# A change to a kernel

A Trainium2 kernel in raw Bass. Each change is traced through the code before it is run; then its result is given, and at the end why.

## The inputs

From the reference program:

~~~python
D_MODEL = 1024
BATCH = 1
SEQ = 2048
DEPTH = 2
DEC_BATCH = 8
DEC_SEQ = 1
PAST_LEN = 16384
PAGE_SIZE = 128
MIX_WIDTH = D_MODEL
GLA_WIDTH = MIX_WIDTH // 2
RET_WIDTH = MIX_WIDTH - GLA_WIDTH
GLA_HEADS = 4
GLA_DV = GLA_WIDTH // GLA_HEADS
GLA_DK = GLA_DV // 2
GLA_RANK = 16
GLA_GATE_TAU = 16.0
RET_HEADS = 4
RET_DV = RET_WIDTH // RET_HEADS
RET_DK = RET_DV // 2
IN_COLS = (2 * GLA_HEADS * GLA_DK + 2 * GLA_WIDTH + GLA_RANK
           + 2 * RET_HEADS * RET_DK + 2 * RET_WIDTH)
CHUNK = 64
ROPE_BASE = 10000.0
EPS = 1e-6
GN_EPS = 1e-5
kernel_name = 'hymba_gla_retnet_hybrid_step'
F32 = jnp.float32
_drawn_inputs = setup_inputs
def setup_inputs(seed: int = 0) -> dict:
    key = jax.random.key(seed)
    ks = jax.random.split(key, 14)
    nrm = jax.random.normal
    return {
        'x_prompt': nrm(ks[0], (BATCH, SEQ, D_MODEL), F32),
        'x_sample': nrm(ks[1], (DEC_BATCH, DEC_SEQ, D_MODEL), F32),
        'state_gla': nrm(ks[2], (DEPTH, DEC_BATCH, GLA_HEADS, GLA_DK, GLA_DV), F32),
        'state_ret': nrm(ks[3], (DEPTH, DEC_BATCH, RET_HEADS, RET_DK, RET_DV), F32),
        'norm_w': 1.0 + 0.05 * nrm(ks[4], (DEPTH, D_MODEL), F32),
        'w_in': nrm(ks[5], (DEPTH, D_MODEL, IN_COLS), F32) * D_MODEL ** -0.5,
        'gla_w2': nrm(ks[6], (DEPTH, GLA_RANK, GLA_HEADS * GLA_DK), F32) * GLA_RANK ** -0.5,
        'gla_b': 0.1 * nrm(ks[7], (DEPTH, GLA_HEADS * GLA_DK), F32),
        'gla_norm_w': 1.0 + 0.05 * nrm(ks[8], (DEPTH, GLA_DV), F32),
        'ret_norm_w': 1.0 + 0.05 * nrm(ks[9], (DEPTH, RET_WIDTH), F32),
        'ret_norm_b': 0.02 * nrm(ks[10], (DEPTH, RET_WIDTH), F32),
        'w_out': nrm(ks[11], (DEPTH, MIX_WIDTH, D_MODEL), F32) * MIX_WIDTH ** -0.5,
        'final_norm_w': 1.0 + 0.05 * nrm(ks[12], (D_MODEL,), F32),
    }
def setup_inputs(seed=0):
    import zlib
    import numpy as np
    out = dict(_drawn_inputs(seed))
    spreads = {}
    factors = {'ret_norm_b': 5.104}
    for name, (base, spread) in spreads.items():
        noise = np.random.default_rng([zlib.crc32(name.encode()), seed]).standard_normal(out[name].shape)
        drawn = base * np.exp(spread * noise) if base else spread * noise
        out[name] = __import__('jax').numpy.asarray(drawn.astype(out[name].dtype))
    for name, factor in factors.items():
        out[name] = (out[name] * factor).astype(out[name].dtype)
    return out
~~~

## The kernel

This version passes the check below. Parts that the changes do not touch are left out, as marked.

~~~python
import itertools
from contextlib import ExitStack
import numpy as np
import concourse.bass as bass
from concourse import mybir
D, SEQ, DEPTH, DECB, PAST = 1024, 2048, 2, 8, 16384
HEADS, DK, DV, RANK = 4, 64, 128, 16
EPS, GN_EPS, TAU, ROPE_BASE = 1e-6, 1e-5, 16.0, 10000.0
TOK = 128
BLK = 512
TPB = BLK // TOK
NBLK = SEQ // BLK
KT = D // 128
GATE = KT * RANK
# ... lines 15 to 19 left out
HALVES = 2 * (SLOTS - 1)
# ... lines 21 to 25 left out
V_X0, V_X1, V_MS, V_NV, V_LAST = 26, 27, 31, 32, 34
MID = TOK // 2 - 1
class Count:
    def __init__(self, sem, per, base=0):
        self.sem, self.per, self.base = sem, per, base
    def at(self, n, k):
        return n * self.per + (self.base + k)
def build(nc, d):
# ... lines 34 to 36 left out
    with ctx:
# ... lines 38 to 44 left out
        xn = sb("xn", [128, TPB, D])
        h_hi = sb("h_hi", [128, KT, BLK], f32r)
        h_lo = sb("h_lo", [128, KT, BLK], f32r)
        m_hi = sb("m_hi", [128, KT, BLK], f32r)
        m_lo = sb("m_lo", [128, KT, BLK], f32r)
# ... lines 50 to 56 left out
        k_t = region[:, 8192:9216].rearrange("p (i n) -> p i n", i=2)
        rope = sb("rope", [128, 2, BLK])
        ex = sb("ex", [128, 2, 2, BLK])
        fin_w = ex[:, 0, :, :].rearrange("p a n -> p (a n)")
        em = sb("em", [128, TPB, 2, 2])
        cc = sb("cc", [128, 2, TPB])
        spare = sb("spare", [128, 32])
# ... lines 64 to 70 stand in the diff
        s_ret = sb("s_ret", [128, 256])
        s_gla = sb("s_gla", [128, 256])
        s_mid = sb("s_mid", [128, 256])
        bns = sb("bns", [128, 2, HEADS, 6])
        agg = sb("agg", [128, 2, HEADS, 2])
        msq = sb("msq", [128, 2, HEADS])
# ... lines 77 to 86 left out
        gmask = sb("gmask", [128, TOK], u8)
        rmask = sb("rmask", [128, HEADS * TOK])
        kdec = sb("kdec", [128, HEADS])
        qdec = sb("qdec", [128, 2, TOK])
        small = sb("small", [128, 16])
        half = sb("half", [128, 24])
        nw = sb("nw", [128, KT])
        par = sb("par", [128, 17])
        parh = sb("parh", [128, 9])
        w2b = sb("w2b", [128, 256])
        wg = sb("wg", [128, KT, 32])
        bias_row = sb("bias_row", [128, 1])
# ... lines 99 to 107 left out
        hs = sb("hs", [128, KT, 32])
        ms = sb("ms", [128, KT, 32])
# ... lines 110 to 121 left out
        bank = [ctx.enter_context(nc.psum_tensor(f"bank{i}", [128, 512], f32)) for i in range(8)]
        P, ATT, OB, ST, X = bank[0:4], bank[4], bank[5], bank[6], bank[7]
        SC = (ATT[:, 0:256], OB[:, 0:256])
        OUT = (ATT[:, 256:512], OB[:, 256:512])
# ... lines 126 to 134 left out
        gate_x, cum_b = Count(sem("gate_x"), 2), Count(sem("cum_b"), 2)
# ... lines 136 to 138 left out
        lr_sb, gate_l, ex_sb, em_sb, ex_one = Count(sem("lr_sb"), 1), Count(sem("gate_l"), 6), Count(sem("ex_sb"), 4), Count(sem("em_sb"), 2), Count(sem("ex_one"), 2)
        k_raw, v_sb, g_tanh, o_sb = Count(sem("k_raw"), 2), Count(sem("v_sb"), 8), Count(sem("g_tanh"), 8), Count(sem("o_sb"), 8)
        m_aff, mhi_sb, hhi_sb, h_sb = Count(sem("m_aff"), 4), Count(sem("mhi_sb"), 8), Count(sem("hhi_sb"), 8), Count(sem("h_sb"), 8)
        la_sb, q_raw, rope_st, qk_gla = Count(sem("la_sb"), 2), Count(sem("q_raw"), 2), Count(sem("rope_st"), 16), Count(sem("qk_gla"), 4)
# ... lines 143 to 149 left out
        s_v = Count(sem("s_v"), V_LAST, base=V_LAST - V_X1)
# ... lines 151 to 156 left out
        columns = itertools.cycle(range(30))
# ... lines 158 to 169 left out
        def in_decode(h):
            kind, j = h // HALVES % NBLK, h % HALVES // 2 + 1
            return kind == 0 and j <= 24 or kind == 1 and j > 24
        def load_half(act, h):
# ... lines 174 to 180 left out
            elif h >= STAGES:
# ... lines 182 to 185 left out
        def split_hi(act, h):
# ... lines 187 to 191 left out
            c = slice(512 * (h % 2), 512 * (h % 2) + 512)
            nc.scalar.activation(w_hi[:, h // 2 % RING, c], stage(h), ACT.Copy).then_inc(hi_done, 1)
        def split_lo(pool, h):
# ... lines 195 to 197 left out
            r, c = h // 2 % RING, slice(512 * (h % 2), 512 * (h % 2) + 512)
            pool.tensor_tensor(w_lo[:, r, c], stage(h), w_hi[:, r, c].bitcast(f32), ALU.subtract).then_inc(lo_done, 1)
# ... lines 200 to 207 left out
        def tile_stats(vec, buf, t, halves=(0, 1)):
# ... lines 209 to 221 left out
        def next_stats(vec, m, first=False):
            if not first:
                vec.wait_ge(x_in.sem, x_in.at(m, 64))
            for t in range(TPB):
                if first:
                    vec.wait_ge(x_first[t], 16)
                i = tile_stats(vec, xn, t)
            i.then_inc(xstat.sem, 1)
            mean_square(vec, xstat, m)
        def next_norm(vec, m):
            vec.wait_ge(rstd_x.sem, rstd_x.at(m, 1))
            for t in range(TPB):
                i = vec.tensor_scalar(xn[:, t, :], xn[:, t, :], xrs[:, t:t + 1], None, ALU.mult)
            i.then_inc(xn_sb.sem, 1)
        def next_hi(act, m, k):
# ... lines 237 to 239 left out
            h4 = xn[:, :, 128 * k:128 * k + 128]
            nc.scalar.activation(h4, (X if k % 2 == 0 else ATT)[:, :].rearrange("p (t n) -> p t n", t=TPB), ACT.Copy, scale=nw[:, k:k + 1]).then_inc(h_sb.sem, 1)
            act.wait_ge(h_sb.sem, h_sb.at(m, k + 1))
            nc.scalar.activation(h_hi[:, k, :].rearrange("p (t n) -> p t n", t=TPB), h4, ACT.Copy).then_inc(hhi_sb.sem, 1)
        def next_lo(vec, m, k):
            vec.wait_ge(hhi_sb.sem, hhi_sb.at(m, k + 1))
            p4 = [a[:, k, :].rearrange("p (t n) -> p t n", t=TPB) for a in (h_lo, h_hi)]
            vec.tensor_tensor(p4[0], xn[:, :, 128 * k:128 * k + 128], p4[1].bitcast(f32), ALU.subtract).then_inc(hlo_sb.sem, 1)
        def next_transpose(pe, m, k):
            if k == 0:
                pe.wait_ge(xn_sb.sem, xn_sb.at(m, 1))
            dst = X if k % 2 == 0 else ATT
            if k >= 2:
                pe.wait_ge(h_sb.sem, h_sb.at(m, k - 1))
            for t in range(TPB):
                i = pe.transpose(dst[:, TOK * t:TOK * t + TOK], xn[:, t, 128 * k:128 * k + 128], ident[:, :])
# ... lines 256 to 258 left out
        def _(sp):
            def window(n, w):
                sp.wait_ge(slot_used, n * SLOTS + (w + RING))
            def load_next(m, t):
# ... lines 263 to 265 left out
                c = m % NBLK * BLK + t * TOK
                sp.dma_start(xn[:, t, :], src[c:c + TOK, :]).then_inc(x_in.sem if m > 0 else x_first[t], 16)
            def load_nw(m):
                sp.dma_start(nw[:, :], d["nw_all"][m, :, :]).then_inc(nw_in.sem, 16)
            def store_out(n, t):
                l, b = n // NBLK, n % NBLK
                rows = slice(b * BLK + t * TOK, b * BLK + t * TOK + TOK)
# ... lines 273 to 281 left out
            def load_par(l):
                sp.dma_start(par[:, :], d["par"][l, :, :]).then_inc(par_in, 16)
                sp.dma_start(w2b[:, :], d["w2b"][l, :, :]).then_inc(par_in, 16)
                sp.dma_start(wg[:, :, :], d["wg"][l, :, :, :]).then_inc(par_in, 16)
# ... lines 286 to 303 left out
            for dst, name in ((ident, "ident"), (xs, "x_sample"), (cum, "cum"), (rmask, "rmask"), (kdec, "kdec"), (qdec, "qdec"),
                              (small, "small"), (gsum, "gsum"), (fin4, "fin4"), (bias_row, "bias_row")):
                sp.dma_start(dst[:], d[name]).then_inc(const_in, 16)
            load_par(0)
            for n in range(DEPTH * NBLK):
# ... lines 309 to 312 left out
                for w in range(20):
# ... lines 314 to 324 left out
                    if b == 1:
# ... lines 326 to 331 left out
                        if w == 9:
                            sp.wait_ge(s_v.sem, s_v.at(l, V_SS[0]))
# ... lines 334 to 338 left out
                        if w == 19:
                            sp.wait_ge(s_v.sem, s_v.at(l, V_SS[1]))
# ... lines 341 to 343 left out
                if b == NBLK - 1 and l < DEPTH - 1:
                    sp.wait_ge(gate_x.sem, gate_x.at(n, 2))
                    sp.wait_ge(s_v.sem, s_v.at(l, V_LAST))
# ... lines 347 to 349 left out
                if b == 1:
                    sp.wait_ge(s_v.sem, s_v.at(l, V_SS[1]))
                for t in range(TPB):
                    window(n, 25 + t)
                    sp.dma_start(y_t[:, t, :], src[b * BLK + t * TOK:b * BLK + t * TOK + TOK, :]).then_inc(res_in.sem, 16)
# ... lines 355 to 364 left out
                if n == (DEPTH - 1) * NBLK + 2:
                    sp.wait_ge(s_v.sem, s_v.at(l, V_LAST))
# ... lines 367 to 376 left out
        def _(pool):
# ... lines 378 to 382 left out
            for c, (s, credit) in enumerate(((slot_used, RING), (stored.sem, 16), (y_add.sem, 8), (st_saved, 32))):
                pool.memset(tmp[:, 0, c:c + 1], 0.0).then_inc(s, credit)
            pool.wait_ge(sets, 5)
            def rsqrt(dst, src, s):
                pool.tensor_tensor(dst, src, half[0:dst.shape[0], 0:dst.shape[-1]], ALU.pow).then_inc(s, 1)
            def final_weight(n, i):
                b, t, c = n % NBLK, 2 + i // 2, slice(512 * (i % 2), 512 * (i % 2) + 512)
# ... lines 390 to 394 left out
            pool.wait_ge(s_v.sem, s_v.at(0, V_NV - V_LAST))
# ... lines 396 to 398 left out
            for l in range(DEPTH):
                def body(l, n, kind):
                    for w in range(SLOTS):
# ... lines 402 to 406 left out
                        if w == 16 and n % NBLK == 2:
                            pool.wait_ge(s_v.sem, s_v.at(l, V_NV))
# ... lines 409 to 417 left out
                        if w in (15, 20) and kind == 1:
                            pool.wait_ge(s_v.sem, s_v.at(l, V_SV[w // 20]))
                            rsqrt(ors[:, :], ovar[:, :], s_p.sem)
                        if 15 <= w < 19:
# ... lines 422 to 424 left out
                                pool.tensor_tensor(m_lo[:, g:g + 4, TOK * t:TOK * t + TOK], tmp[:, t % 2, :].rearrange("p (h n) -> p h n", h=4),
                                                   m_hi[:, g:g + 4, TOK * t:TOK * t + TOK].bitcast(f32), ALU.subtract).then_inc(mlo_sb.sem, 1)
# ... lines 427 to 433 left out
        def _(pe):
            pe.wait_ge(const_in, 160)
            def sample_sum(l):
                pe.wait_ge(s_v.sem, s_v.at(l, V_MS - V_LAST))
                if l > 0:
                    pe.wait_ge(o_sb.sem, o_sb.at((l - 1) * NBLK + 2, 4))
                pe.matmul((ATT if l > 0 else ST)[:, 0:2], gsum[:, :], sms[:, :], start=True, stop=True).then_inc(xsum_ps.sem, 1)
            sample_sum(0)
            for k in range(KT):
                next_transpose(pe, 0, k)
            for l in range(DEPTH):
                def body(l, n, kind):
                    def hT_slot0():
                        pe.wait_ge(hlo_sb.sem, hlo_sb.at(n, 8))
                        if n == 0:
                            sample_transposed(l)
# ... lines 450 to 457 stand in the diff
                            for k in range(KT):
                                i = pe.matmul(X[0:32, 128:136], wg[:, k, :], hs[:, k, 0:8], start=(k == 0), stop=(k == KT - 1))
                            i.then_inc(lrs_ps.sem, 1)
                    def sample_transposed(l):
                        pe.wait_ge(s_v.sem, s_v.at(l, 0))
                        for c in range(2):
                            i = pe.transpose(ST[:, 128 * c:128 * c + 128], xsn[:, 128 * c:128 * c + 128], ident[:, :])
                        i.then_inc(xs_t.sem, 1)
                    def unit_slot(u, s):
# ... lines 467 to 470 left out
                        for q in range(4):
# ... lines 472 to 475 left out
                            for kk in range(2):
# ... lines 477 to 480 left out
                                if natural:
                                    cols = slice(512 * kk, 512 * kk + 512)
                                    tile = slice(TOK * q, TOK * q + TOK)
                                    prods = [(a_hi[:, k, tile], w_hi[:, r, cols]), (a_hi[:, k, tile], w_lo[:, r, cols]), (a_lo[:, k, tile], w_hi[:, r, cols])]
                                else:
                                    cols = slice(512 * kk + 128 * q, 512 * kk + 128 * q + 128)
# ... lines 487 to 492 left out
                        if kind == 0 and u < 6:
# ... lines 494 to 499 left out
                        if kind == 1 and u >= 6:
                            if u == 6 and s == 0:
                                pe.wait_ge(s_v.sem, s_v.at(l, V_MIX))
                                pe.wait_ge(o_sb.sem, o_sb.at(n, 8))
                            if u == 7 and s == 0:
                                pe.wait_ge(s_v.sem, s_v.at(l, V_X0))
                            for kk in range(2):
                                k = (2 * s + kk + 4) % 8
                                for c in range(4):
                                    i = pe.matmul(OB[32 * c:32 * c + 32, 0:128], ms[:, k, :], stage(first + kk)[:, 128 * c:128 * c + 128],
                                                  start=(s == 0 and kk == 0), stop=(s == 3 and kk == 1))
                        i.then_inc(slot_used, 1)
                    def free_sample_bank(u):
                        if u == 1:
                            pe.wait_ge(z_sb.sem, z_sb.at(l, 1))
                        elif u == 2:
                            pe.wait_ge(kn_sb.sem, kn_sb.at(n, 2))
                        elif u == 3:
                            pe.wait_ge(sret_sb.sem, sret_sb.at(n, 4))
                        elif u == 4:
                            pe.wait_ge(z_sb.sem, z_sb.at(l, 4))
                        elif u == 5:
                            pe.wait_ge(kn_sb.sem, kn_sb.at(n, 4))
                    def z_transposed(dst, u):
                        pe.wait_ge(z_sb.sem, z_sb.at(l, u + 1))
                        pe.transpose(dst, z_u, ident[:, :]).then_inc(zt_ps.sem, 1)
                    def sample_outputs(g):
# ... lines 527 to 530 left out
                        pe.wait_ge(s_v.sem, s_v.at(l, V_SS[g]))
# ... lines 532 to 536 left out
                    def sample_outputs_t(g):
                        pe.wait_ge(s_v.sem, s_v.at(l, V_SN[g]))
                        pe.wait_ge(kn_sb.sem, kn_sb.at(n, 4)) if g else pe.wait_ge(o_sb.sem, o_sb.at(n, 4))
                        for c in range(4):
                            i = pe.transpose((ATT, X)[g][:, 128 * c:128 * c + 128], o_d[:, 128 * c:128 * c + 128], ident[:, :])
                        i.then_inc(ot_ps.sem, 1)
                    def sample_work(w):
                        if kind == 0:
                            if w == 2:
                                pe.wait_ge(lrs_sb.sem, lrs_sb.at(l, 1))
                                for q in range(2):
                                    i = pe.matmul(X[:, 144 + 8 * q:152 + 8 * q], w2b[0:32, 128 * q:128 * q + 128], lr_s[:, :], start=True, stop=True)
# ... lines 549 to 551 left out
                            if w == 13:
                                pe.wait_ge(o_sb.sem, o_sb.at(n, 4))
                                z_transposed(ATT[:, 0:128], 2)
                            if w == 17:
                                pe.wait_ge(zt_sb.sem, zt_sb.at(l, 2))
                                z_transposed(ATT[:, 0:128], 3)
                            if w == 25:
                                pe.wait_ge(o_sb.sem, o_sb.at(n, 8))
                                z_transposed(ATT[:, 0:128], 5)
                        if kind == 1:
# ... lines 562 to 570 left out
                    def free_bank(u, q):
                        if u == 0:
                            pe.wait_ge(y_add.sem, n * 8 + (4 + q + 1))
                        elif u == 1:
                            pe.wait_ge(q_raw.sem, q_raw.at(n, q + 1)) if q < 2 else pe.wait_ge(k_raw.sem, k_raw.at(n, q - 1))
                        elif u == 2:
                            pe.wait_ge(v_sb.sem, v_sb.at(n, q + 1))
                        elif u == 3:
                            pe.wait_ge(g_silu.sem, g_silu.at(n, q + 1))
                        elif u == 4:
                            pe.wait_ge(qk_gla.sem, qk_gla.at(n, q + 1))
                        elif u == 5:
                            pe.wait_ge(v_sb.sem, v_sb.at(n, 4 + q + 1))
                        elif u == 6:
# ... lines 585 to 587 left out
                    def keys_natural(g):
                        if g == 0:
                            pe.wait_ge(rope_st.sem, rope_st.at(n, 8))
                            pe.wait_ge(em_sb.sem, em_sb.at(n, 1))
                            if kind == 0:
                                pe.wait_ge(zt_sb.sem, zt_sb.at(l, 1))
                        else:
# ... lines 595 to 597 left out
                            if kind == 0:
                                pe.wait_ge(zt_sb.sem, zt_sb.at(l, 3))
                            if kind == 1:
                                pe.wait_ge(s_v.sem, s_v.at(l, V_SO[0]))
                        for t in range(TPB):
                            for p in range(2):
                                c = 256 * (t % 2) + 128 * p
                                i = pe.transpose((X, ATT)[t // 2][:, c:c + 128], k_t[:, p, TOK * t:TOK * t + TOK], ident[:, :])
                            if t % 2 == 1:
                                i.then_inc(kn_ps.sem, 1)
                    def scores(g, t):
                        tile = slice(TOK * t, TOK * t + TOK)
# ... lines 610 to 616 left out
                        for p in range(2):
                            for hh in range(2):
                                r = slice(64 * hh, 64 * hh + 64)
                                i = pe.matmul(SC[hh][:, 128 * p:128 * p + 128], k_t[r, p, tile], q_t[r, p, tile], start=True, stop=True)
                        i.then_inc(att_ps.sem, 1)
                    def outputs(g, t):
                        tile = slice(TOK * t, TOK * t + TOK)
# ... lines 624 to 626 left out
                        if t == 0 and kind == 0:
# ... lines 628 to 635 left out
                        for p in range(2):
                            for hh in range(2):
                                h, c = 2 * p + hh, slice(128 * p, 128 * p + 128)
                                pe.matmul(OUT[hh][:, c], a[:, h, :], v_n[:, t, 128 * h:128 * h + 128], start=(p == 0), stop=False, skip_group_check=True)
                        for p in range(2):
                            for hh in range(2):
                                r, c = slice(64 * hh, 64 * hh + 64), slice(128 * p, 128 * p + 128)
                                i = pe.matmul(OUT[hh][:, c], q_t[r, p, tile], s[r, c], start=False, stop=(p == 1), skip_group_check=True)
                        i.then_inc(o_ps.sem, 1)
                    def state_update(g, t):
                        if g == 1 and t == 0 and kind == 1:
                            pe.wait_ge(od_sb.sem, od_sb.at(l, 2))
                        for p in range(2):
                            for hh in range(2):
                                h, r = 2 * p + hh, slice(64 * hh, 64 * hh + 64)
                                i = pe.matmul(ST[r, 128 * p:128 * p + 128], k_n[:, t, 64 * h:64 * h + 64], v_n[:, t, 128 * h:128 * h + 128], start=True, stop=True)
                        i.then_inc(st_ps.sem, 1)
                    def mixed_t(g, t):
                        pe.wait_ge(normed.sem, normed.at(n, 4 * g + t + 1))
                        dst = X if g == 0 or t % 2 == 0 else ST
                        if g == 0:
                            pe.wait_ge(kn_sb.sem, kn_sb.at(n, 2)) if t == 0 else pe.wait_ge(m_aff.sem, m_aff.at(n, t))
                            if kind == 0:
                                pe.wait_ge(z_sb.sem, z_sb.at(l, 3))
                            if kind == 1:
                                pe.wait_ge(od_sb.sem, od_sb.at(l, 1))
                        elif t < 2:
                            pe.wait_ge(kn_sb.sem, kn_sb.at(n, 4))
                            pe.wait_ge(sgla_sb.sem, sgla_sb.at(n, 8))
                            if kind == 0:
                                pe.wait_ge(z_sb.sem, z_sb.at(l, 6))
                            if kind == 1:
                                pe.wait_ge(s_v.sem, s_v.at(l, V_SO[1]))
                        else:
                            pe.wait_ge(mix_sb.sem, mix_sb.at(n, 4 + t - 1))
                        for h in range(HEADS):
                            i = pe.transpose(dst[:, 128 * h:128 * h + 128], o_n[:, t, 128 * h:128 * h + 128], ident[:, :])
                        i.then_inc(mt_ps.sem, 1)
                    hT_slot0()
                    sample_work(0)
                    for w in range(1, SLOTS):
                        u, s = (w - 1) // 4, (w - 1) % 4
                        if u == 6 and s == 0:
# ... lines 679 to 693 stand in the diff
                                for t in range(TPB):
                                    i = pe.matmul(dst[:, TOK * t:TOK * t + TOK], la[:, t, 128 * p:128 * p + 128], cum[:, :], start=True, stop=True)
                                i.then_inc(cum_b.sem, 1)
                        if w in (7, 19):
                            keys_natural(w // 19)
                        for g, first in ((0, 8), (1, 20)):
# ... lines 700 to 711 left out
                        if 27 <= w < 31:
                            for k in (2 * (w - 27), 2 * (w - 27) + 1):
                                if k == 0:
                                    pe.wait_ge(mix_sb.sem, mix_sb.at(n, 7))
                                if k == 1:
                                    pe.wait_ge(att_sb.sem, att_sb.at(n, 8))
                                    if kind == 0:
# ... lines 719 to 726 left out
        def _(act):
# ... lines 728 to 738 left out
            for k in range(KT):
                next_hi(act, 0, k)
            for l in range(DEPTH):
                def body(l, n, kind):
                    def z_out(w):
# ... lines 744 to 746 left out
                        elif u == 4:
                            act.wait_ge(v_out, l * 32 + 16)
                        act.wait_ge(slot_used, n * SLOTS + (w + RING))
                        dst = z_v if u in (1, 4) else z_u
                        nc.scalar.activation(dst, (ST if Z_BANK[u] == "S" else X)[:, 0:128], ACT.Copy).then_inc(z_sb.sem, 1)
                    def sample_work(w):
                        if kind == 1 and w in (12, 18):
# ... lines 754 to 756 left out
                        if kind != 0:
                            return
                        if w == 2:
                            act.wait_ge(lrs_ps.sem, lrs_ps.at(l, 1))
                            nc.scalar.activation(lr_s[0:RANK, :], X[0:RANK, 128:136], ACT.Copy).then_inc(lrs_sb.sem, 1)
                        if w == 3:
# ... lines 763 to 767 left out
                            nc.scalar.activation(gt[:, :], gt[:, :], ACT.Ln, bias=1.0).then_inc(gl_s.sem, 1)
                        if w in (7, 14, 18, 26):
                            c = (7, 14, 18, 26).index(w)
                            act.wait_ge(zt_ps.sem, zt_ps.at(l, c + 1))
                            nc.scalar.activation(z_t[:, 4 * c:4 * c + 4, :], (X[:, 256:384] if c == 0 else ATT[:, 0:128]).rearrange("p (a b) -> p a b", b=32)[:, :, 0:8],
                                                 ACT.Copy).then_inc(zt_sb.sem, 1)
                        if w == 7:
                            act.wait_ge(s_v.sem, s_v.at(l, V_LA))
                            nc.scalar.activation(al[:, :], al[:, :], ACT.Exp, scale=1.0 / TAU).then_inc(al_s.sem, 1)
                        if w == 27:
                            act.wait_ge(zt_sb.sem, zt_sb.at(l, 4))
                            for g in range(2):
                                nc.scalar.activation(sg_s[:, 32 * g:32 * g + 32].rearrange("p (a b) -> p a b", b=8), z_t[:, 4 + 8 * g:8 + 8 * g, :],
                                                     ACT.Tanh, scale=0.5).then_inc(tg_s.sem, 1)
                    for w in range(SLOTS):
# ... lines 783 to 789 stand in the diff
                            for q in range(2):
                                wait_bank(act, n, 0, 2 + q)
                                nc.scalar.activation(k_t[:, q, :], P[2 + q][:, :], ACT.Copy).then_inc(k_raw.sem, 1)
                        if w in (9, 21):
                            g = w // 21
                            if g == 0 and n <= NBLK * (DEPTH - 1):
# ... lines 796 to 805 left out
                                nc.scalar.activation(g_t[:, q, :], P[q][:, :], ACT.Tanh, scale=0.5).then_inc(g_tanh.sem, 1)
                        if kind == 0 and w in Z_READ:
                            z_out(w)
                        for h in (2 * (w + AHEAD - 1), 2 * (w + AHEAD - 1) + 1) if w > 0 else ():
                            split_hi(act, n * HALVES + h)
                            load_half(act, n * HALVES + h + 2)
                        sample_work(w)
                        if w == 2:
                            for hf, src in ((0, ATT), (1, OB)):
                                act.wait_ge(gate_x.sem, gate_x.at(n, hf + 1))
                                nc.scalar.activation(tmp[:, hf, :], src[:, :], ACT.Abs).then_inc(gate_l.sem, 1)
                                act.wait_ge(gate_l.sem, gate_l.at(n, 3 * hf + 1))
                                nc.scalar.activation(tmp[:, hf, :], tmp[:, hf, :], ACT.Exp, scale=-1.0).then_inc(gate_l.sem, 1)
                                act.wait_ge(gate_l.sem, gate_l.at(n, 3 * hf + 2))
                                nc.scalar.activation(tmp[:, hf, :], tmp[:, hf, :], ACT.Ln, bias=1.0).then_inc(gate_l.sem, 1)
                        if w == 6:
                            for p, src in ((0, ATT), (1, OB)):
                                act.wait_ge(cum_b.sem, cum_b.at(n, p + 1))
                                if p == 0 and n > NBLK * (DEPTH - 1):
# ... lines 825 to 827 left out
                                nc.scalar.activation(em[:, :, p, 0], src[:, MID:BLK:TOK], ACT.Exp).then_inc(em_sb.sem, 1)
                            for p in range(2):
                                act.wait_ge(ex_sb.sem, ex_sb.at(n, 2 * p + 2))
                                nc.scalar.activation(ex[:, p, :, MID:BLK:TOK], half[:, 0:2 * TPB].rearrange("p (a b) -> p a b", a=2), ACT.Exp, scale=0.0).then_inc(ex_one.sem, 1)
# ... lines 832 to 843 left out
                        if 14 <= w < 18:
# ... lines 845 to 848 left out
                            for h in range(HEADS):
                                i = nc.scalar.activation(tmp[:, t % 2, 128 * h:128 * h + 128], X[:, 128 * h:128 * h + 128], ACT.Identity,
                                                         scale=parh[:, 1 + h:2 + h], bias=parh[:, 5 + h:6 + h])
                            i.then_inc(m_aff.sem, 1)
                        if 15 <= w < 19:
                            t = w - 15
                            act.wait_ge(mix_sb.sem, mix_sb.at(n, t + 1))
                            nc.scalar.activation(m_hi[:, 4:8, TOK * t:TOK * t + TOK], tmp[:, t % 2, :].rearrange("p (h n) -> p h n", h=4), ACT.Copy).then_inc(mhi_sb.sem, 1)
# ... lines 857 to 862 left out
        def _(vec):
# ... lines 864 to 866 left out
            def step(i):
                i.then_inc(s_v.sem, 1)
            def sample_stats(l):
                step(vec.bn_stats(sbn[:, :], xs[:, :]))
                vec.wait_ge(s_v.sem, s_v.at(l, V_X1 + 1 - V_LAST))
                apart()
                step(vec.bn_aggr(sagg[:, :], sbn[:, :]))
                vec.wait_ge(s_v.sem, s_v.at(l, V_X1 + 2 - V_LAST))
                step(vec.tensor_tensor(smsq[:, :], sagg[:, 0:1], sagg[:, 0:1], ALU.mult))
                vec.wait_ge(s_v.sem, s_v.at(l, V_X1 + 3 - V_LAST))
                step(vec.tensor_tensor(sms[:, 0:1], smsq[:, :], sagg[:, 1:2], ALU.add))
            def sample_mean(l):
                vec.wait_ge(xsum_ps.sem, xsum_ps.at(l, 1))
                step(vec.tensor_scalar(svar[:, :], (ATT if l > 0 else ST)[:, 0:1], EPS, None, ALU.add))
            def sample_norm(l):
# ... lines 882 to 885 left out
                else:
                    vec.wait_ge(s_v.sem, s_v.at(l, -1))
                    step(vec.tensor_tensor(xsn[:, :], xsn[:, :], fin4[:, :], ALU.mult))
            vec.tensor_scalar(gmask[:, :], rmask[:, 0:TOK], 0.0, None, ALU.is_gt)
            for a in (hs, ms):
                vec.tensor_copy(a[:, :, 8:32], spare[:, 31:32].unsqueeze(2).to_broadcast([128, KT, 24]))
# ... lines 892 to 896 left out
            for k in range(KT):
                next_lo(vec, 0, k)
            for l in range(DEPTH):
                def body(l, n, kind):
                    def done(k):
                        vec.wait_ge(s_v.sem, s_v.at(l, k))
# ... lines 903 to 912 left out
                    def sample_gate():
                        vec.wait_ge(gl_s.sem, gl_s.at(l, 3))
                        step(vec.scalar_tensor_tensor(al[:, :], X[:, 144:160], 0.0, gt[:, :], ALU.min, ALU.subtract))
                    def sample_q_ret():
# ... lines 917 to 926 left out
                        for hh in range(2):
                            r = slice(64 * hh, 64 * hh + 64)
                            vec.tensor_copy(q_s[r, 0, :, :, hh], rot[r, 0:2, :])
                        step(vec.tensor_copy(k_s[:, 0, :, :], rot[:, 2:4, :]))
                    def sample_q_gla():
                        vec.wait_ge(zt_sb.sem, zt_sb.at(l, 3))
                        for hh in range(2):
                            r = slice(64 * hh, 64 * hh + 64)
# ... lines 935 to 975 left out
                    def sample_normed(g):
                        vec.wait_ge(s_p.sem, s_p.at(l, g + 1))
                        for c in range(4):
                            oc = o_d[:, 128 * c:128 * c + 128]
                            if g == 0:
                                i = vec.tensor_scalar(oc, oc, oagg[:, c, 0:1], ors[:, c:c + 1], ALU.subtract, ALU.mult)
# ... lines 982 to 984 left out
                    def sample_affine(g):
                        vec.wait_ge(ot_ps.sem, ot_ps.at(l, g + 1))
                        src = (ATT, X)[g][:, :].rearrange("p (i a j r) -> p i a j r", i=2, a=2, j=4)
                        dst = o_s[:, 32 * g:32 * g + 32].rearrange("p (i h a j) -> p i h a j", i=2, h=2, a=2)
                        for i in range(2):
                            for hh in range(2):
                                h = 2 * i + hh
                                if g == 0:
                                    x = vec.tensor_scalar(dst[:, i, hh, :, :], src[:, i, :, :, hh], parh[:, 1 + h:2 + h], parh[:, 5 + h:6 + h], ALU.mult, ALU.add)
                                else:
                                    x = vec.tensor_scalar(dst[:, i, hh, :, :], src[:, i, :, :, hh], parh[:, 0:1], None, ALU.mult)
                        step(x)
                    def sample_mixed():
# ... lines 998 to 1003 left out
                        for g in range(2):
                            c = slice(32 * g, 32 * g + 32)
                            i = vec.tensor_tensor(ms[:, 4 - 4 * g:8 - 4 * g, 0:8], o_s[:, c].rearrange("p (a b) -> p a b", b=8), sg_s[:, c].rearrange("p (a b) -> p a b", b=8), ALU.mult)
                        step(i)
                    def sample_residual(u):
                        vec.wait_ge(slot_used, n * SLOTS + (4 * (6 + u) + 5 + RING))
                        c = slice(128 * u, 128 * u + 128)
                        step(vec.tensor_tensor(xs[:, c], OB[:, 0:128], xs[:, c], ALU.add))
                    def sample_work(w):
                        if kind == 0:
# ... lines 1014 to 1019 left out
                        if kind == 1:
# ... lines 1021 to 1042 left out
                        if n % NBLK == 2:
                            if w == 8:
                                done(V_X1)
# ... lines 1046 to 1048 left out
                    def keys(g):
                        for hf, src in ((0, X), (1, ATT)):
                            vec.wait_ge(kn_ps.sem, kn_ps.at(n, 2 * g + hf + 1))
                            dst = k_n[:, 2 * hf:2 * hf + 2, :]
                            if g == 0:
                                vec.tensor_tensor(dst.rearrange("p t (h n) -> p t h n", h=HEADS), src[:, :].rearrange("p (t h n) -> p t h n", t=2, h=HEADS),
                                                  kdec[:, :].unsqueeze(1).unsqueeze(3).to_broadcast([128, 2, HEADS, DK]), ALU.mult).then_inc(kn_sb.sem, 1)
                            else:
                                vec.tensor_copy(dst, src[:, :].rearrange("p (t n) -> p t n", t=2)).then_inc(kn_sb.sem, 1)
                    def scores(g, t):
# ... lines 1059 to 1061 left out
                        for hh in range(2):
# ... lines 1063 to 1066 left out
                            else:
                                i = vec.copy_predicated(a_gla[:, :, :].rearrange("p (i h) n -> p i h n", h=2)[:, :, hh, :],
                                                        gmask[:, :].unsqueeze(1).to_broadcast([128, 2, TOK]), a3)
                        i.then_inc(att_sb.sem, 1)
                    def state(g, t):
                        vec.wait_ge(st_ps.sem, st_ps.at(n, 4 * g + t + 1))
                        if g == 0:
                            if t > 0:
                                vec.wait_ge(sret_sb.sem, sret_sb.at(n, t))
                            for p in range(2):
                                c = slice(128 * p, 128 * p + 128)
# ... lines 1078 to 1083 left out
                        for p in range(2):
                            c = slice(128 * p, 128 * p + 128)
# ... lines 1086 to 1108 left out
                    def norm(g, t):
                        z = t % 2
                        vec.wait_ge(rstd_o.sem, rstd_o.at(n, 4 * g + t + 1))
                        for h in range(HEADS):
                            oh = o_n[:, t, 128 * h:128 * h + 128]
                            if g == 0:
                                i = vec.tensor_scalar(oh, oh, agg[:, z, h, 0:1], rstd[:, z, h:h + 1], ALU.subtract, ALU.mult)
# ... lines 1116 to 1122 left out
                    def mixed(g, t):
                        gate = g_t[:, :, TOK * t:TOK * t + TOK]
                        dst = tmp[:, t % 2, :].rearrange("p (h n) -> p h n", h=HEADS)
                        if g == 0:
# ... lines 1127 to 1129 left out
                            vec.tensor_tensor(dst, dst, gate, ALU.mult).then_inc(mix_sb.sem, 1)
                        else:
# ... lines 1132 to 1136 left out
                            vec.scalar_tensor_tensor(dst, src, parh[:, 0:1], gate, ALU.mult, ALU.mult).then_inc(mix_sb.sem, 1)
                            tile = slice(TOK * t, TOK * t + TOK)
                            vec.wait_ge(mix_sb.sem, mix_sb.at(n, 4 + t + 1))
                            vec.tensor_copy(m_hi[:, 0:4, tile], dst).then_inc(mhi_sb.sem, 1)
                            vec.wait_ge(mhi_sb.sem, mhi_sb.at(n, 4 + t + 1))
                            vec.tensor_tensor(m_lo[:, 0:4, tile], dst, m_hi[:, 0:4, tile].bitcast(f32), ALU.subtract).then_inc(mlo_sb.sem, 1)
                    def rotate():
                        for p in range(2):
# ... lines 1145 to 1147 left out
                            elif p == 0:
                                vec.wait_ge(yn_sb.sem, yn_sb.at((n - 1) % NBLK, 2))
                            q4 = [a.rearrange("p (t n) -> p t n", t=TPB) for a in (q_t[:, p, :], P[p][:, :])]
                            vec.tensor_tensor(q4[0], q4[1], qdec[:, p, :].unsqueeze(1).to_broadcast([128, TPB, TOK]), ALU.mult).then_inc(q_raw.sem, 1)
                        vec.wait_ge(rope_in.sem, rope_in.at(n, 16))
                        vec.wait_ge(la_sb.sem, la_sb.at(n, 2))
                        c = 0
                        for i_ in (2, 3, 0, 1):
                            buf = q_t[:, i_, :] if i_ < 2 else k_t[:, i_ - 2, :]
# ... lines 1157 to 1170 left out
                            c += 4
                    if n == 0:
                        sample_start(l)
                    for w in range(1, SLOTS):
                        if kind == 0 and w == 2:
                            clear_states()
                        if w in (3, 4):
                            hf = w - 3
                            vec.wait_ge(gate_l.sem, gate_l.at(n, 3 * hf + 3))
                            vec.scalar_tensor_tensor(la[:, 2 * hf:2 * hf + 2, :].rearrange("p a n -> p (a n)"), (ATT, OB)[hf][:, :], 0.0, tmp[:, hf, :],
                                                     ALU.min, ALU.subtract).then_inc(la_sb.sem, 1)
                        if w == 5:
                            rotate()
                        if w == 8:
                            vec.wait_ge(ex_one.sem, ex_one.at(n, 2))
                            vec.wait_ge(em_sb.sem, em_sb.at(n, 2))
                            for p in range(2):
                                i = vec.tensor_tensor(cc[:, p, 0:TPB - 1], ex[:, p, 0, TOK - 1:BLK - TOK:TOK], em[:, 1:TPB, p, 0], ALU.mult)
                            i.then_inc(cc_sb.sem, 1)
                            for p in range(2):
                                c = slice(128 * p, 128 * p + 128)
# ... lines 1192 to 1195 left out
                        if w == 17:
# ... lines 1197 to 1199 left out
                            for p in range(2):
                                wait_bank(vec, n, 3, 2 + p)
                                vec.tensor_tensor(k_t[:, p, :], P[2 + p][:, :], ex[:, p, 1, :], ALU.mult).then_inc(qk_gla.sem, 1)
# ... lines 1203 to 1206 left out
                        if w == 18 and kind == 1:
# ... lines 1208 to 1248 left out
                    if kind == 1:
# ... lines 1250 to 1261 left out
def rotary_tables():
    row = np.arange(128) % 64
# ... lines 1264 to 1275 left out
    qdec = np.stack([gamma[2 * p + head][:, None] ** (np.arange(TOK) + 1.0)[None, :] for p in range(2)], axis=1).astype(np.float32)
# ... lines 1277 to 1280 left out
    for p in range(2):
        small[:, 4 + p] = gamma[2 * p + head]
        small[:, 6 + p] = gamma[2 * p + head] ** TOK
    return out, qdec, small, gamma
def kernel(x_prompt, x_sample, state_gla, state_ret, norm_w, w_in, gla_w2, gla_b,
# ... lines 1286 to 1288 left out
    f = {k: np.asarray(v) for k, v in dict(x_prompt=x_prompt, x_sample=x_sample, state_gla=state_gla, state_ret=state_ret,
         norm_w=norm_w, w_in=w_in, gla_w2=gla_w2, gla_b=gla_b, gla_norm_w=gla_norm_w, ret_norm_w=ret_norm_w,
# ... lines 1291 to 1304 left out
    for l in range(DEPTH):
        par[l, :, 0:8] = f["norm_w"][l].reshape(KT, 128).T
        par[l, :, 8] = f["gla_norm_w"][l]
        par[l, :, 9:13] = f["ret_norm_w"][l].reshape(HEADS, DV).T
        par[l, :, 13:17] = f["ret_norm_b"][l].reshape(HEADS, DV).T
    nw_all = np.stack([par[min(m // NBLK, DEPTH - 1), :, 0:8] for m in range(DEPTH * NBLK + 1)])
# ... lines 1311 to 1321 stand in the diff
    rope, qdec, small, gamma = rotary_tables()
    s_, t_ = np.arange(TOK)[:, None], np.arange(TOK)[None, :]
    cum = (((s_ <= t_).astype(np.float32) - (s_ <= MID)) / TAU).astype(np.float32)
    cum[:, MID] = ((s_ <= MID) / TAU)[:, 0]
    rmask = np.stack([(s_ <= t_) * gamma[h] ** -(s_ + 1.0) * DK ** -0.5 for h in range(HEADS)], axis=1).reshape(128, 512).astype(np.float32)
    kdec = (gamma[None, :] ** (TOK - 1.0 - np.arange(TOK))[:, None] * DK ** -0.5).astype(np.float32)
# ... lines 1328 to 1333 left out
    ins = dict(
        x_prompt=f["x_prompt"].reshape(SEQ, D), x_sample=by_group(f["x_sample"]),
        state_gla=state_in(f["state_gla"], np.arange(64)), state_ret=state_in(f["state_ret"], perm),
        w_slots=slots, par=par, nw_all=nw_all, w2b=w2b, wg=wg, bias_row=bias_row, rope=rope, small=small, cum=cum, rmask=rmask, kdec=kdec, qdec=qdec,
# ... lines 1338 to 1343 left out
    for name, a in ins.items():
        arrays["in_" + name] = np.ascontiguousarray(a)
        d[name] = nc.dram_tensor("in_" + name, a.shape, mybir.dt.from_np(a.dtype), kind="ExternalInput").ap()
    for name, shape in outs.items():
        kind = "Internal" if name in ("acts", "v_s") else "ExternalOutput"
        d[name] = nc.dram_tensor("out_" + name, shape, mybir.dt.float32, kind=kind).ap()
# ... lines 1350 to 1359 left out
    same = np.arange(64)
# ... lines 1361 to 1363 left out
~~~

## The check

Each version is built for the chip and then run in the instruction-level simulator with its race detector on. The run must end, and the outputs must be finite and agree with the reference within bounds. A version can fail by a data race, a semaphore race, a deadlock, NaN or inf, wrong values, a read of memory that it has not written, or a refusal by the build. The simulator fills memory that was never written with NaN and refuses most reads of bytes that still belong to an earlier tile.

## Change 1, to the kernel above

~~~diff
--- before.py
+++ after.py
@@ -64,7 +64,7 @@
         la = sb("la", [128, TPB, 256])
         tmp = sb("tmp", [128, 2, BLK])
         r_tmp = tmp[:, 0, :]
-        lr_t = k_t[:, 0, :]
+        lr_t = k_t[:, 0, 0:TOK]
         k_n = sb("k_n", [128, TPB, 256])
         a_ret = tmp[:, 1, :].rearrange("p (h n) -> p h n", h=HEADS)
         a_gla = sb("a_gla", [128, HEADS, TOK])
@@ -450,8 +450,8 @@
                         if kind == 0:
                             pe.wait_ge(par_in, l * 48 + 48)
                         for k in range(KT):
-                            r = slice(32 * (k % 4), 32 * (k % 4) + 32)
-                            i = pe.matmul(ATT[r, :].rearrange("p (t n) -> p t n", t=TPB), wg[:, k, :], xn[:, :, 128 * k:128 * k + 128], start=(k < 4), stop=(k >= 4))
+                            for t in range(TPB):
+                                i = pe.matmul(ATT[32 * t:32 * t + 32, 0:TOK], wg[:, k, :], xn[:, t, 128 * k:128 * k + 128], start=(k == 0), stop=(k == KT - 1))
                         i.then_inc(slot_used, 1)
                         if kind == 0:
                             pe.wait_ge(s_v.sem, s_v.at(l, V_H))
@@ -679,15 +679,14 @@
                             pe.wait_ge(mlo_sb.sem, mlo_sb.at(n, 4))
                         unit_slot(u, s)
                         if w == 1:
-                            for hf, dst in ((0, ATT), (1, OB)):
-                                if hf == 0:
-                                    pe.wait_ge(lr_sb.sem, lr_sb.at(n, 1))
-                                elif kind == 2:
-                                    pe.wait_ge(s_v.sem, s_v.at(l, V_X1))
-                                for t2 in range(2):
-                                    t = 2 * hf + t2
-                                    i = pe.matmul(dst[:, 256 * t2:256 * t2 + 256], lr_t[:, TOK * t:TOK * t + TOK], w2b[:, :], start=True, stop=True)
-                                i.then_inc(gate_x.sem, 1)
+                            pe.wait_ge(lr_sb.sem, lr_sb.at(n, 1))
+                            if kind == 2:
+                                pe.wait_ge(s_v.sem, s_v.at(l, V_X1))
+                            for t in (0, 2, 1, 3):
+                                r, dst = slice(32 * t, 32 * t + 32), (ATT, OB)[t // 2]
+                                i = pe.matmul(dst[:, 256 * (t % 2):256 * (t % 2) + 256], lr_t[r, :], w2b[r, :], start=True, stop=True)
+                                if t % 2 == 1:
+                                    i.then_inc(gate_x.sem, 1)
                         if w == 4:
                             for p, dst in ((0, ATT), (1, OB)):
                                 pe.wait_ge(la_sb.sem, la_sb.at(n, 2))
@@ -783,7 +782,7 @@
                         if w == 1:
                             act.wait_ge(slot_used, n * SLOTS + (1 + RING))
                             act.wait_ge(const_in, 160)
-                            nc.scalar.activation(lr_t, ATT[:, :], ACT.Identity, bias=bias_row[:, :]).then_inc(lr_sb.sem, 1)
+                            nc.scalar.activation(lr_t, ATT[:, 0:TOK], ACT.Identity, bias=bias_row[:, :]).then_inc(lr_sb.sem, 1)
                             if n > NBLK * (DEPTH - 1):
                                 final_scale(n - 1)
                         if w == 5:
@@ -1311,11 +1310,11 @@
     w2b = np.zeros((DEPTH, 128, 256), np.float32)
     for j in range(4):
         w2b[:, 32 * j:32 * j + RANK] = f["gla_w2"]
-    w2b[:, RANK] = f["gla_b"]
+        w2b[:, 32 * j + RANK] = f["gla_b"]
     wg = np.zeros((DEPTH, 128, KT, 32), np.float32)
     wg[:, :, :, 0:RANK] = w_in[:, :, cols[4]:cols[5]].reshape(DEPTH, KT, 128, RANK).transpose(0, 2, 1, 3)
     bias_row = np.zeros((128, 1), np.float32)
-    bias_row[RANK] = 1.0
+    bias_row[RANK::32] = 1.0
     def state_in(s, order):
         s = s[:, :, :, order, :].reshape(DEPTH, DECB, 2, 2, 64, DV)
         return np.ascontiguousarray(s.transpose(0, 2, 3, 4, 1, 5).reshape(DEPTH * 2, 128, DECB, DV))
~~~

### Trace

1. The diff, in order.
 - `lr_t` shrinks from `k_t[:, 0, :]` to `k_t[:, 0, 0:TOK]`, so 128 columns.
 - `hT_slot0` now accumulates token tile t into `ATT[32*t:32*t+32, 0:TOK]` over all eight k. Before, each output quadrant held part of the k sum for all tiles.
 - At `w == 1` the gate matmuls contract 32 rows, `lr_t[r, :]` with `w2b[r, :]`. The order is t = 0, 2, 1, 3, the banks are ATT, OB, ATT, OB, and `gate_x` rises at t = 1 and t = 3. The kind 2 wait on `V_X1` moves ahead of all four.
 - ACT's activation reads `ATT[:, 0:TOK]`.
 - On the host, `gla_b` goes to rows 16, 48, 80, 112 of `w2b`, and `bias_row` is 1 at the same rows.

2. Low-rank product. At k=0, t=0 the operands are `wg[:, 0, :]` [128, 32] and `xn[:, 0, 0:128]` [128, 128], with output on partitions 0-31, columns 0-127, start true. At k=0, t=3 the output is on partitions 96-127. At k=4, t=2 it adds on partitions 64-95. At k=7, t=3 it stops and carries the `slot_used` increment. Do four open groups in one bank clear each other? The Trainium skill's PSUM page gives the zero region as the bank times the written 32-partition quadrants, and each t owns one quadrant. The groups are independent. They differ in column tile and all contract 128 rows, so they share no bank across row tiles. The sum over k is complete in each quadrant.

3. Readiness of the bank for that product. `pe.wait_ge(hlo_sb.sem, hlo_sb.at(n, 8))` stands before it. `next_lo` for k=7 follows `hhi_sb` 8, which follows `h_sb` 8, the last ACT read of the transposes from X and ATT. Columns 128:512 of ATT are first written by the gate matmuls, later than before, so this order covers them.

4. Activation. Input and output are both [128, 128], the input in PSUM and the output in SBUF. Every one of the 128 partitions of ATT columns 0-127 was written in step 2. Columns 16-31 of `wg` are zero, so row 32t+16 becomes 0 + 1 and rows 32t+17 to 32t+31 become 0. ACT waits for `slot_used` at `n * SLOTS + (1 + RING)`, the increment on the last matmul of the product.

5. Values. For t=3, `lr_t[96:128, :]` holds 16 low-rank rows, a one and zeros. `w2b[96:128, :]` holds `gla_w2`, `gla_b` and zeros. The product gives the gate logits plus one bias. For t=0, the same with rows 0-31. The bias is counted once per tile, because only 32 rows are contracted. The sample path uses `w2b[0:32, ...]`, whose contents are unchanged. Each [128, 256] output takes half a bank: t=0 and t=2 columns 0:256, t=1 and t=3 columns 256:512. The readers' mapping `la[:, 2*hf:2*hf+2, :]` still matches.

6. Legality. `lr_t[r, :]` and `w2b[r, :]` both start at partition 0, 32, 64 or 96, which are row tile positions. Both are 32 rows in SBUF. The 256 fp32 columns fit in one bank.

7. Unwritten bytes. `k_t[:, 0, 128:512]` is no longer filled by this activation. The only changed reader takes 0:128, and ACT's w == 5 copy later writes `k_t[:, q, :]` in full. No gap opens there.

8. Semaphores. Per block `gate_x` rises twice, matching `Count(sem("gate_x"), 2)`. ACT waits for value 2n+1 before it reads ATT and 2n+2 before it reads OB. Could t=3 finish before t=1 and supply the first count? The TensorE page states that matmuls complete in program order even when packed, so the count at 2n+1 is that of t=1. The DMA that waits for `gate_x.at(n, 2)` before reloading also sees all four finished.

9. The moved wait. Can `V_X1` depend on this block's gates? It is the last residual step of the preceding kind 1 block, and `sample_residual(1)` waits for `slot_used` at 33 + RING in block n, a slot PE has already passed. The gates of the kind 2 block come later on VectorE. No cycle appears. Kinds 0 and 1 take OB with the same preceding waits as before.

10. PSUM between the four gate matmuls. t=0 uses array rows 0-31 and writes ATT, all four quadrants. t=2 uses rows 64-95 and writes OB. t=1 uses rows 32-63 and writes ATT, all four quadrants. t=3 uses rows 96-127 and writes OB. Does anything order t=0 against t=1? No wait stands in the loop; the only waits are ahead of it. The instruction between them uses a third row tile and another bank, so it does not hold t=1 back. The TensorE page gives packed matmuls of different row groups a start distance of about 4 ns, while 256 columns take over 100 ns. All four therefore run together.

11. Is queue order sufficient, since the columns are disjoint? The PSUM page says different row tiles may not access one bank at the same time, that software must synchronise them, and that such writes in one bank and quadrant raise a collision. Disjoint columns do not help. The pairs are t=0 with t=1 in ATT and t=2 with t=3 in OB, in every block.

12. Comparison with the neighbours. `scores` sends rows 0-63 to `SC[0]` in ATT and rows 64-127 to `SC[1]` in OB. The second half of `outputs` does likewise with `OUT[hh]`. Each bank sees one row tile there. The removed gate matmuls contracted 128 rows, so they were not tiled at all. The new loop is the first printed place with two row tiles in one bank.

13. Weighing. Values, bias, counts, shapes and waits hold. The remaining fault is the pair of different row tiles in one bank with only queue order between them, first met at n=0, w=1. The forecast is a PSUM bank conflict. The doubt is whether the race detector treats the alternation 0, 2, 1, 3 as sufficient separation.

Verdict before the run: it fails with a data race (chance of passing: 33 in 100).

### Result

The version failed with a data race.

~~~text
PsumBankConflict: PSUM bank conflict (core 0): PE WRITE(bank4) and the earlier PE WRITE(bank4) both use PSUM bank 4, partitions 0-31, and nothing orders them: the earlier instruction is PE instruction #108 and engine PE is only synchronized with PE instructions through #67. PSUM collision: two Tensor Engine matmuls from different row tiles (stationary operands at SBUF partitions 0 and 32, tiling mode 32x128) write the same PSUM bank quadrant (partitions 0-127 and 0-127) without ordering. The PE array runs different row tiles of one tiling mode concurrently; on trn2 this is NRT error 1004 (PSUM_COLLISION) at 4 or more fp32 columns per matmul and silently wrong sums at 1-2 columns.
Prior Instruction I-1881 :  PE Matmult wait:S[lr_sb]>=1 out=[dt.float32@bank4_set:[[512, 128], [1, 256]]] in=[dt.float32@w2b_set:[[256, 32], [1, 256]], dt.float32@region_set+8192:[[9216, 32], [1, 128]]] start_tensor_calc=True stop_tensor_calc=True tile_size=(32, 128) tile_position=(0, 0) 
Current Instruction I-1883 :  PE Matmult out=[dt.float32@bank4_set+256:[[512, 128], [1, 256]]] in=[dt.float32@w2b_set+8192:[[256, 32], [1, 256]], dt.float32@region_set+303104:[[9216, 32], [1, 128]]] start_tensor_calc=True stop_tensor_calc=True tile_size=(32, 128) tile_position=(32, 0)  update:S[gate_x]++1
~~~

## Trying a fix

Steps 10 and 11 found it: I-1881 is t=0 (tile position (0, 0)) and I-1883 is t=1 ((32, 0), bank4_set+256), both in ATT, bank 4. A repair can make t=1 and t=3 wait for completion of t=0 and t=2, which keeps the 32-row products.

~~~diff
--- before.py
+++ after.py
@@ -134,4 +134,5 @@
         proj = Count(sem("proj"), 24)
         gate_x, cum_b = Count(sem("gate_x"), 2), Count(sem("cum_b"), 2)
+        gate_half = Count(sem("gate_half"), 2)
         kn_ps, kn_sb = Count(sem("kn_ps"), 4), Count(sem("kn_sb"), 4)
         att_ps, o_ps, st_ps, mt_ps = (Count(sem(n), 8) for n in ("att_ps", "o_ps", "st_ps", "mt_ps"))
@@ -684,8 +685,9 @@
                                 pe.wait_ge(s_v.sem, s_v.at(l, V_X1))
                             for t in (0, 2, 1, 3):
+                                if t == 1:
+                                    pe.wait_ge(gate_half.sem, gate_half.at(n, 2))
                                 r, dst = slice(32 * t, 32 * t + 32), (ATT, OB)[t // 2]
                                 i = pe.matmul(dst[:, 256 * (t % 2):256 * (t % 2) + 256], lr_t[r, :], w2b[r, :], start=True, stop=True)
-                                if t % 2 == 1:
-                                    i.then_inc(gate_x.sem, 1)
+                                i.then_inc((gate_x if t % 2 == 1 else gate_half).sem, 1)
                         if w == 4:
                             for p, dst in ((0, ATT), (1, OB)):
~~~

`gate_half` rises at t=0 and t=2, and PE waits for 2n+2 before t=1, so both banks are free of the earlier row tile when t=1 and t=3 start. The next block's increments come after that wait. `gate_x` keeps two rises per block, now each after both early products. The risk is one more semaphore in a helper whose line is left out, or a later fault that the first error hid; both seem small. Chance of passing: 88 in 100.

The patched version passed the check.

The run confirms that `gate_half` orders the row tiles in both banks and that the added semaphore builds; the patched version was not run on a chip. It cures the fault and keeps the 32-row products, the bank placement and the host changes. It gives up the overlap of the early pair with the late pair, and t=1 also waits for t=2, which writes the other bank.

## Why change 1 failed

The deciding rule is on the Trainium skill's PSUM page: different row tiles may not access one bank at the same time, and software must order them. The message reports it for one bank quadrant, and each of these outputs covers all four. Before the change each gate matmul contracted all 128 rows, so no two row tiles existed here. A chip would be harmed too: the page measured error 1004 at 4 or more fp32 columns, and these matmuls have 256 (this kernel not run there).

The trace in hindsight. The verdict before the run was right. Steps 10 and 11 decided it, and the failing run settled the doubt in step 13: the alternation 0, 2, 1, 3 does not count as separation. Step 9, which calls `V_X1` the last residual step of the preceding kind 1 block, rests partly on left-out lines; the patched version keeps that wait ahead of the loop and ends without a deadlock in the simulator. The values, bias and count of `gate_x` increments in steps 2 to 8 are consistent with its pass. It also keeps the column placement of step 5 and the ACT wait at 2n+1 of step 8, so the pass covers both.

To carry over. When a full 128-row matmul is split into 32-row products at different start partitions, list the row tile and PSUM bank of each. Two row tiles of one tiling mode that write one bank quadrant need a completion wait or an explicit drain between them; disjoint columns or a matmul to another bank in between do not order them.
